# A change to a kernel

A Trainium2 kernel in raw Bass. Each change is traced through the code before it is run; then its result is given, and at the end why.

## The inputs

From the reference program:

~~~python
D_MODEL = 1024
BATCH = 1
SEQ = 512
DEPTH = 2
GRID_W = 64
Q_BLOCK = 128
N_BRANCHES = 4
BRANCH_WIDTH = 256
A_Q_HEADS = 4
A_KV_HEADS = 2
A_HEAD_DIM = 64
ROPE_THETA = 10000.0
SSM_HEADS = 4
SSM_HEAD_DIM = 64
SSM_GROUPS = 2
SSM_STATE = 128
SSM_CONV = 5
SSM_CHUNK = 128
DIFF_HEADS = 4
DIFF_QK_DIM = 32
DIFF_V_DIM = 64
REL_BUCKETS = 32
REL_MAX_DIST = 128
SGU_GROUPS = 4
SGU_GROUP_DIM = 64
SGU_CHUNK = 128
N_EXPERTS = 16
EC_CAPACITY = 2
D_FF_EXPERT = 1024
PLE_DIM = 256
EPS = 1e-6
IN_SIZES = (
    A_Q_HEADS * A_HEAD_DIM, A_KV_HEADS * A_HEAD_DIM, A_KV_HEADS * A_HEAD_DIM,
    SSM_HEADS * SSM_HEAD_DIM, SSM_HEADS * SSM_HEAD_DIM,
    SSM_GROUPS * SSM_STATE, SSM_GROUPS * SSM_STATE, SSM_HEADS, SSM_HEADS,
    DIFF_HEADS * 2 * DIFF_QK_DIM, DIFF_HEADS * 2 * DIFF_QK_DIM, DIFF_HEADS * DIFF_V_DIM,
    2 * SGU_GROUPS * SGU_GROUP_DIM,
)
IN_WIDTH = sum(IN_SIZES)
CONV_CH = SSM_HEADS * SSM_HEAD_DIM + 2 * SSM_GROUPS * SSM_STATE
N_MIXERS = 2
def setup_inputs(seed=0):
    out = dict(first_inputs(seed))
    for name, value in second_inputs(seed + 1).items():
        if name != "x":
            out[name + "_2"] = value
    return out
def setup_inputs(seed=0):
    import zlib
    import numpy as np
    out = dict(_drawn_inputs(seed))
    spreads = {}
    factors = {'g_qnorm': 6.839, 'g_knorm': 6.635, 'd_skip': 2.954, 'g_ple': 3.607, 'ffn_conv_b_2': 2.77}
    for name, (base, spread) in spreads.items():
        noise = np.random.default_rng([zlib.crc32(name.encode()), seed]).standard_normal(out[name].shape)
        drawn = base * np.exp(spread * noise) if base else spread * noise
        out[name] = __import__('jax').numpy.asarray(drawn.astype(out[name].dtype))
    for name, factor in factors.items():
        out[name] = (out[name] * factor).astype(out[name].dtype)
    return out
~~~

## The kernel

This version passes the check below. Parts that the changes do not touch are left out, as marked.

~~~python
import math
from contextlib import ExitStack, contextmanager
import concourse.bass as bass
import numpy as np
from concourse import mybir
F32 = mybir.dt.float32
F32R = mybir.dt.float32r
ALU = mybir.AluOpType
ACT = mybir.ActivationFunctionType
AXX = mybir.AxisListType.X
P = 128
S = 512
D = 1024
TB = S // P
KT = D // P
# ... lines 16 to 18 left out
REL_W = 1024
# ... lines 20 to 36 left out
class Signal:
    def __init__(self, nc, ctx, name):
        self.sem = ctx.enter_context(nc.semaphore(name))
        self.base = 0
        self.made = 0
    def inc(self):
        self.made += 1
        return self.sem, 1
    def dma(self):
        self.made += 16
        return self.sem, 16
    def ge(self, n):
        return self.sem, self.base + n
# ... lines 50 to 81 left out
    def __init__(self, srcs, groups, needs=None, pre_act=None, pre_dve=None):
        self.srcs, self.groups, self.needs, self.pre_act, self.pre_dve = srcs, groups, needs, pre_act, pre_dve
# ... lines 84 to 87 left out
class Ring:
    def __init__(self, v, ctx, size, raw_slots, at=None):
        nc, sig = v.nc, v.sig
        def sb(name, i, dt):
            if at is None:
                return ctx.enter_context(nc.sbuf_tensor(v.name(f"{name}{i}"), [P, size], dt))
# ... lines 94 to 98 left out
        self.loaded = [sig(f"w_loaded{i}") for i in range(raw_slots)]
        self.hi_made, self.lo_made = sig("w_hi_made"), sig("w_lo_made")
        self.hi_start, self.lo_start = self.hi_made.made, self.lo_made.made
        self.tiles, self.due, self.elems, self.summed = 0, {}, {}, {}
# ... lines 103 to 107 left out
    def load(self, sp, n, srcs):
        if n in self.due:
            return
        if n >= self.RAW:
            sp.wait_ge(*self.lo_ready(n - self.RAW))
        s = self.loaded[n % self.RAW]
        for at, src in srcs:
            k, c = src.shape[1:]
            sp.dma_start(self.raw[n % self.RAW][:, at:at + k * c].rearrange("p (k c) -> p k c", k=k), src).then_inc(*s.dma())
        self.due[n], self.elems[n] = s.made, elements(srcs)
# ... lines 118 to 126 left out
    def rest(self, dve, n):
        if n < self.rests:
            return
        self.rests = n + 1
        dve.wait_ge(*self.hi_ready(n))
        e = self.elems[n]
        dve.tensor_tensor(self.w_lo[n % 2][:, 0:e], self.raw[n % self.RAW][:, 0:e], self.w_hi[n % 2][:, 0:e].bitcast(F32),
                          ALU.subtract).then_inc(*self.lo_made.inc())
class Dense:
    def __init__(self, v, ctx, tiles, raw_slots=3, banks=None, at=None, ring=None):
        self.v, self.tiles = v, tiles
        sig = v.sig
        self.ring = ring or Ring(v, ctx, max(t.elems for t in tiles), raw_slots, at)
        self.n0 = self.ring.tiles
        self.ring.tiles += len(tiles)
        self.first, self.flat = [], []
# ... lines 143 to 146 left out
        summed = sig("group_summed")
# ... lines 148 to 150 left out
        self.bank, self.before, last_in = [], [], {}
        for k in range(len(self.flat)):
            bank = banks[k % len(banks)]
# ... lines 154 to 176 left out
    def run(self, pool=None, after_load=None, side=None, lead=None, tail=None, following=()):
        v, tiles, first, flat, ring, n0 = self.v, self.tiles, self.first, self.flat, self.ring, self.n0
        act_n, dve_n, count = self.act_n, self.dve_n, len(self.tiles)
        nc, sig = v.nc, v.sig
        summed, act_took, dve_took = sig("group_summed"), sig("act_took"), sig("dve_took")
# ... lines 182 to 190 left out
        with nc.Block() as block:
# ... lines 192 to 208 left out
            def _(act):
# ... lines 210 to 213 left out
                for n, t in enumerate(tiles):
# ... lines 215 to 220 left out
                    for i, g in enumerate(t.groups):
                        if g.act:
                            act.wait_ge(*summed.ge(first[n] + i + 1))
                            g.act(act, self.bank[first[n] + i]).then_inc(*act_took.inc())
# ... lines 225 to 231 left out
            def _(dve):
# ... lines 233 to 236 left out
                for n, t in enumerate(tiles):
# ... lines 238 to 244 left out
                    for i, g in enumerate(t.groups):
                        if g.dve:
                            k = first[n] + i
                            dve.wait_ge(*summed.ge(k + 1))
                            if act_n[k]:
                                dve.wait_ge(*act_took.ge(act_n[k]))
                            g.dve(dve, self.bank[k]).then_inc(*dve_took.inc())
# ... lines 252 to 264 left out
            def first_tile_by_rows(pe):
# ... lines 266 to 283 left out
                for i, ins in enumerate(last):
                    ins.then_inc(*summed.inc())
            @block.tensor
            def _(pe):
                if lead:
                    lead.pe_start(pe)
                for n, t in enumerate(tiles):
                    if lead and n == lead.tile:
                        lead.pe_before_tile(pe)
                    pe.wait_ge(*ring.lo_ready(n0 + n))
# ... lines 294 to 303 left out
                    for i, g in enumerate(t.groups):
# ... lines 305 to 315 left out
                        last.then_inc(*summed.inc())
# ... lines 317 to 323 left out
class Norm:
    tile = 0
    def __init__(self, v, turn, gains, sq, dense=None, groups=None):
        def sig(name):
            return v.sig(f"{name}{turn}")
        self.v, self.gains, self.sq, self.bank = v, gains, sq, v.ps[7]
        self.squares, self.gathered, self.summed, self.rms, self.rstd, self.rows, self.scaled, self.hi_done, self.lo_done = (
            sig(n) for n in Norm.SIGNALS)
        self.squares_before, self.gathered_before = self.squares.made, self.gathered.made
        self.kt_of = {}
        if dense:
            took = v.sig("dve_took")
            self.kt_of = {k: kt for kt, k in enumerate(groups)}
            self.adds = [(took.sem, took.base + dense.dve_n[k]) for k in groups]
# ... lines 338 to 340 left out
    def squared(self, n):
        return self.squares.sem, self.squares_before + n
    def gathered_to(self, n):
        return self.gathered.sem, self.gathered_before + n
    def square(self, act, kt):
        act.wait_ge(*self.added(kt))
        act.activation(self.sq[:, kt, :], self.v.x[:, kt, :], ACT.Square).then_inc(*self.squares.inc())
    def gather_squares(self, eng):
        for kt in range(1, 6):
            eng.wait_ge(*self.squared(kt + 1))
            if kt >= 2:
                eng.wait_ge(*self.gathered_to(kt - 1))
            eng.tensor_tensor(self.sq[:, 0, :], self.sq[:, 0, :], self.sq[:, kt, :], ALU.add).then_inc(*self.gathered.inc())
    def sums(self, pe):
        pe.wait_ge(*self.gathered_to(5))
        for n, kt in enumerate((0, 6, 7)):
            if n:
                pe.wait_ge(*self.squared(kt + 1))
            for tb in range(TB):
                last = pe.matmul(self.bank[:, tb:tb + 1], self.sq[:, kt, tb * P:(tb + 1) * P], self.v.ones[:, 0:1], start=(n == 0 and tb == 0), stop=(n == 2 and tb == TB - 1))
        last.then_inc(*self.summed.inc())
    def root_table(self, act):
        act.activation(self.v.unused[:], self.v.ones[:, 0:TB], ACT.Sqrt)
    def root(self, act):
        act.wait_ge(*self.summed.ge(1))
        act.activation(self.v.rms[:], self.bank[:, 0:TB], ACT.Sqrt, scale=1.0 / D, bias=self.v.eps[:, 0:1]).then_inc(*self.rms.inc())
    def reciprocal(self, dve):
        dve.wait_ge(*self.rms.ge(1))
        dve.reciprocal(self.v.rstd[:], self.v.rms[:]).then_inc(*self.rstd.inc())
    def spread_to(self, pe, bank, per_token):
        for tb in range(TB):
            last = pe.matmul(bank[:, tb * P:(tb + 1) * P], per_token[:, tb:tb + 1].to_broadcast([P, P]), self.v.ident[:], start=True, stop=True)
        last.then_inc(*self.rows.inc())
    def spread(self, pe):
        pe.wait_ge(*self.rstd.ge(1))
# ... lines 376 to 379 left out
        for kt in range(KT):
# ... lines 381 to 384 left out
        for kt in range(KT):
            dve.wait_ge(*self.hi_done.ge(kt + 1))
            dve.tensor_tensor(v.h_lo[:, kt, :], v.h_plain[:, kt, :], v.h_hi[:, kt, :].bitcast(F32), ALU.subtract).then_inc(*self.lo_done.inc())
    def tail_act(self, act, k):
        kt = self.kt_of.get(k)
        if kt is not None and kt < KT - 1:
            self.square(act, kt)
        elif kt == KT - 1:
            self.root_table(act)
    def tail_pe(self, pe, k):
        pass
    def tail_pool(self, pool):
        self.gather_squares(pool)
    def pool_start(self, pool):
        pass
    def pe_start(self, pe):
        pass
    def act_start(self, act):
        self.square(act, KT - 1)
        self.root(act)
    def dve_start(self, dve):
        self.reciprocal(dve)
    def pe_before_tile(self, pe):
        self.sums(pe)
        self.spread(pe)
    def act_main(self, act):
        v = self.v
        for kt in range(KT):
            act.wait_ge(*self.scaled.ge(kt + 1))
            act.activation(v.h_hi[:, kt, :], v.h_plain[:, kt, :], ACT.Copy).then_inc(*self.hi_done.inc())
    def dve_main(self, dve):
        self.scale(dve)
        self.low(dve)
# ... lines 418 to 423 stand in the diff
        self.second_sum, self.x_gained, self.pair_order = v.sig("second_sum"), v.sig("x_gained"), v.sig("double_norm_order")
    def part(self, pe, kt):
        pe.wait_ge(*self.squared(kt + 1))
        for tb in range(TB):
            last = pe.matmul(self.bank[:, 2 * tb:2 * tb + 2], self.sq[:, kt, tb * P:(tb + 1) * P], self.v.ones_gain[:, kt, :],
                             start=(kt == 0 and tb == 0), stop=(kt == KT - 1 and tb == TB - 1))
        return last
    def tail_pe(self, pe, k):
        kt = self.kt_of.get(k)
        if kt:
            self.part(pe, kt - 1)
    def tail_pool(self, pool):
        pass
    def sum_of(self, i):
        return self.bank[:, 0:2 * TB].rearrange("p (b c) -> p b c", c=2)[:, :, i]
    def act_start(self, act):
        v = self.v
        self.square(act, KT - 1)
        act.wait_ge(*self.summed.ge(1))
        act.activation(v.rms[:], self.sum_of(0), ACT.Sqrt, scale=1.0 / D, bias=v.eps[:, 0:1]).then_inc(*self.rms.inc())
        act.wait_ge(*self.second_sum.ge(1))
        act.activation(v.rms2[:], v.rstd2[:], ACT.Sqrt, scale=1.0 / D, bias=v.eps[:, 0:1]).then_inc(*self.rms.inc())
    def dve_start(self, dve):
        v = self.v
        order = Order(dve, self.pair_order)
        dve.wait_ge(*self.rms.ge(1))
        order(dve.reciprocal(v.rstd[:], v.rms[:]))
        order(dve.tensor_tensor(v.rstd2[:], v.rstd[:], v.rstd[:], ALU.mult))
        dve.tensor_tensor(v.rstd2[:], v.rstd2[:], self.sum_of(1), ALU.mult).then_inc(*self.second_sum.inc())
        dve.wait_ge(*self.rms.ge(2))
        order(dve.reciprocal(v.rstd2[:], v.rms2[:]))
        dve.tensor_tensor(v.rstd2[:], v.rstd2[:], v.rstd[:], ALU.mult).then_inc(*self.rstd.inc())
    def pe_before_tile(self, pe):
        self.part(pe, KT - 1).then_inc(*self.summed.inc())
        pe.wait_ge(*self.rstd.ge(1))
        self.spread_to(pe, self.bank, self.v.rstd2)
        self.spread_to(pe, self.v.ps[6], self.v.rstd)
# ... lines 461 to 463 left out
        for kt in kts:
            dve.scalar_tensor_tensor(out=v.x[:, kt, :], in0=v.x[:, kt, :], scalar=v.gains[:, 48 + kt:49 + kt], in1=v.ps[6][:],
                                     op0=ALU.mult, op1=ALU.mult).then_inc(*self.x_gained.inc())
def last_norm(v, norm):
    nc, sig = v.nc, v.sig
    ready, stored = sig("out_ready"), sig("out_stored")
    with nc.Block() as block:
        @block.sync
        def _(sp):
            for kt in range(KT):
                sp.wait_ge(*ready.ge(kt + 1))
                sp.dma_start(v.out[kt * P:(kt + 1) * P, :], v.x[:, kt, :]).then_inc(*stored.dma())
# ... lines 476 to 480 left out
        def _(dve):
            norm.dve_start(dve)
            dve.wait_ge(*norm.rows.ge(1))
# ... lines 484 to 490 left out
def h_slices(v, kt, c0=0, n=S):
# ... lines 492 to 496 left out
def tokens_out(v, tb, cols, n, act=None, dve=None):
# ... lines 498 to 505 left out
    tiles = []
# ... lines 507 to 513 left out
class SmallValues:
    def __init__(self, v, layer):
        self.v, self.layer = v, slice(layer, layer + 1)
        self.cols_loaded, self.prods, self.exps = v.sig("cols_loaded"), v.sig("lambda_sums"), v.sig("lambda_exps")
    def load(self, sp):
        v = self.v
        sp.dma_start(v.cols[:], v.io["cols"][self.layer, :, :].rearrange("a p c -> p (a c)")).then_inc(*self.cols_loaded.dma())
        sp.dma_start(v.w_router[:], v.io["w_router"][self.layer, :, :].rearrange("a (k p) e -> p (a k) e", p=P)).then_inc(*self.cols_loaded.dma())
# ... lines 522 to 524 left out
    def wire(self, tiles):
        tiles[2].pre_dve, tiles[3].pre_act, tiles[4].pre_dve = self.dve_sums, self.act, self.dve_lambda
    def act(self, act):
        v, c, prods, exps = self.v, self.v.col, self.prods, self.exps
        act.wait_ge(*prods.ge(2))
        act.activation(v.small[:, 2:3], v.small[:, 0:1], ACT.Exp).then_inc(*exps.inc())
        act.activation(v.small[:, 3:4], v.small[:, 1:2], ACT.Exp).then_inc(*exps.inc())
        act.activation(v.expa[:], c("a_log"), ACT.Exp).then_inc(*exps.inc())
    def dve_sums(self, dve):
        v, c, prods = self.v, self.v.col, self.prods
        order = Order(dve, v.sig("dve_order"))
        dve.wait_ge(*self.cols_loaded.ge(32))
        lv = c("lam_vec")
        for i in range(2):
            order(dve.tensor_tensor(v.lam_tmp[:], lv[:, i * 64:i * 64 + 32], lv[:, i * 64 + 32:i * 64 + 64], ALU.mult))
            dve.tensor_reduce(v.small[:, i:i + 1], v.lam_tmp[:], AXX, ALU.add).then_inc(*prods.inc())
            dve.wait_ge(*prods.ge(i + 1))
        dve.tensor_scalar(v.gq[:], c("g_q"), 64.0 ** -0.5, None, ALU.mult)
        dve.tensor_scalar(v.gdiff[:], c("g_diff"), c("lam_init")[:, 1:2], None, ALU.mult)
        at = COLS["conv_w"][0]
        dve.tensor_scalar(v.conv_half[:], v.cols[:, at:at + 36], 0.5, None, ALU.mult)
    def dve_lambda(self, dve):
        v, c = self.v, self.v.col
        order = Order(dve, v.sig("dve_order"))
        dve.wait_ge(*self.exps.ge(3))
        order(dve.tensor_tensor(v.small[:, 4:5], v.small[:, 3:4], v.small[:, 2:3], ALU.subtract))
        order(dve.tensor_tensor(v.neg_lam[:], v.small[:, 4:5], c("lam_init")[:, 0:1], ALU.subtract))
# ... lines 552 to 612 stand in the diff
            (19, 20, 21, 22, 23), (20, 21, 22, 23, 24))
    GQA = tuple((26 + 2 * u, 27 + 2 * u, 28 + 2 * u, 29 + 2 * u, 30 + 2 * u) for u in range(8))
    CONV = (21, 22, 25, 26, 27, 29)
    CONV_GATE = (22, 23, 26, 27, 29, 30)
    SSM = (52, 56, 60, 64)
    def __init__(self, v):
        nc, sig = v.nc, v.sig
        K = 1024
        def place(name, shape, at, dt=F32):
            return nc.alloc_sbuf_tensor_at(v.name(name), shape, dt, offset=v.layer_base + at)
        self.v, self.sig = v, sig
        self.br_hi, self.br_lo = place("branch_hi", [P, 8, S], 0, F32R), place("branch_lo", [P, 8, S], 16 * K, F32R)
        xbc_at = 32 * K
        z_at = xbc_at + 6 * (S + 4) * 4
        acc_at = z_at + 4 * K
        gate_at = acc_at + 16 * K
        e_at = gate_at + 6 * K
        self.xbc, self.z = place("xbc", [P, 6, S + 4], xbc_at), place("z", [P, 2, S], z_at)
        self.acc = place("merged", [P, KT, S], acc_at)
        self.gate = [place(f"gate{i}", [P, S], gate_at + 2 * K * i) for i in range(3)]
        self.m_hi, self.m_lo = place("merged_hi", [P, KT, S], e_at, F32R), place("merged_lo", [P, KT, S], e_at + 16 * K, F32R)
        self.uv = place("uv", [P, 4, S], xbc_at)
        self.ws, self.bs = place("w_spatial_t", [P, 4, P], xbc_at + 8 * K), place("b_spatial", [P, 2, P], xbc_at + 10 * K)
        self.v_tok = place("v_tok", [P, TB, 256], z_at)
        self.rel = place("rel_bias", [P, 4, 896], acc_at)
# ... lines 638 to 653 left out
        self.sq = [place("squares0", [P, S], 6 * K), place("squares1", [P, S], z_at), place("squares2", [P, S], z_at + 2 * K)]
# ... lines 655 to 666 left out
    def order(self, eng, ins):
        s = self.sig("mixer_order")
        ins.then_inc(*s.inc())
        eng.wait_ge(s.sem, s.made)
    def pe_mid(self, pe, slot):
        for u, (_, _, _, second, out) in enumerate(self.DIFF):
            if out == slot:
                self.values(pe, "diff", u, self.dval, slice(0, 4))
        for u, (_, _, _, second, out) in enumerate(self.DIFF):
            if second == slot:
                self.turn(pe, "diff", u, 1)
        for u, (_, _, _, second, out) in enumerate(self.GQA):
            if out == slot:
                self.values(pe, "gqa", u, self.val, None)
        for u, (_, _, _, second, out) in enumerate(self.GQA):
# ... lines 682 to 690 left out
        for kind, units in (("diff", self.DIFF), ("gqa", self.GQA)):
# ... lines 692 to 736 left out
        for kind, units in (("diff", self.DIFF), ("gqa", self.GQA)):
# ... lines 738 to 794 left out
        for u, (at, norm, _, _, _) in enumerate(self.DIFF):
            if at == slot:
                self.diff_maxima(dve, u)
        for u, (at, norm, _, _, _) in enumerate(self.DIFF):
            if norm == slot:
                self.diff_normalise(dve, u)
        for u, (at, norm, _, _, out) in enumerate(self.GQA):
# ... lines 802 to 841 left out
    def pool(self, pool):
        sig = self.sig
# ... lines 844 to 849 left out
        for j in range(4):
            g, d = divmod(j, 2)
            for i in range(2):
# ... lines 853 to 855 left out
                pool.tensor_tensor(self.steps[i][:], self.strict[:, d:d + 1, :].to_broadcast([P, TB, P]),
                                   self.dta[:, :, at:at + 1].to_broadcast([P, TB, P]), ALU.mult).then_inc(*sig("decay_steps_ready").inc())
# ... lines 858 to 862 left out
    def roots(self, act, name, n, width, tiles, banks):
        summed, logs, rstd = (self.sig(name + s) for s in ("_summed", "_logs", "_rstd"))
# ... lines 865 to 1145 left out
    def ssm_x_copy(self, act):
        act.wait_ge(*self.sig("gqa_taken").ge(2))
        for i in range(2):
            act.wait_ge(*self.sig("ssm_x_turned").ge(i + 1))
            act.activation(self.x_tok[:, :, i * P:(i + 1) * P], self.v.ps[4 + i][:].rearrange("p (b c) -> p b c", b=TB), ACT.Copy).then_inc(*self.sig("ssm_x_copied").inc())
# ... lines 1151 to 1155 left out
    def ssm_b_copy(self, act):
        for g in range(2):
            act.wait_ge(*self.sig("ssm_b_turned").ge(g + 1))
            act.activation(self.b_tok[:, :, g * P:(g + 1) * P], self.v.ps[6 + g][:].rearrange("p (b c) -> p b c", b=TB), ACT.Copy).then_inc(*self.sig("ssm_b_copied").inc())
# ... lines 1160 to 1168 left out
    def ssm_sums(self, pe):
# ... lines 1170 to 1174 left out
        pe.matmul(self.v.ps[3][:, 32:64], self.v.ones[:], self.dta[:], start=True, stop=True).then_inc(*self.sig("decay_sums").inc())
# ... lines 1176 to 1178 left out
    def ssm_operands(self, dve, j):
# ... lines 1180 to 1183 left out
        dve.tensor_tensor(self.gm[:].rearrange("p (b l) -> p b l", b=TB), self.v.ps[2][:].rearrange("p (b l) -> p b l", b=TB),
                          self.v.tri[:, d:d + 1, :].to_broadcast([P, TB, P]), ALU.mult).then_inc(*self.sig("g_masked").inc())
# ... lines 1186 to 1237 left out
    def ssm_carry(self, dve, j):
# ... lines 1239 to 1242 left out
        src, prev = self.v.ps[7], self.prev
# ... lines 1244 to 1311 left out
    def y_high(self, act):
        for g in range(2):
            act.wait_ge(*self.sig("y_scaled").ge(g + 1))
            act.activation(self.branch(1, g)[0], self.y[g][:], ACT.Copy).then_inc(*self.sig("y_hi").inc())
# ... lines 1316 to 1320 left out
def mixer_first(v):
    w_in = v.io["w_in"][v.layer, :, :].rearrange("a k n -> (a k) n")
    return [[(0, w_rows(w_in, at, 256))] for at in (CU, CV)]
def mixer(v, lead, turn):
    nc, sig, layer = v.nc, v.sig, v.layer
# ... lines 1326 to 1349 left out
    tiles = [features(CU, [gelu_to(m.uv[:, b, :]) for b in range(2)]), features(CV, [gelu_to(m.uv[:, 2 + b, :]) for b in range(2)]),
             features(CDQ, [scaled_query(b) for b in range(2)]), features(CDK, [copy_to(m.dk[:, b, :]) for b in range(2)]),
             Tile([(0, w_rows(w_in, CDV, 256))], [tokens_out(v, tb, 256, 256, copy_to(m.dval[:, tb, :])) for tb in range(TB)]),
             features(CQ, [copy_to(m.q[:, b, :]) for b in range(2)]),
             Tile([(0, w_rows(w_in, CKV, 256))], [features_out(v, 0, 256, copy_to(m.kf[:]))] + [
                 Group([(h_slices(v, kt, tb * P, P), (kt * 256 + P, P)) for kt in range(KT)], P, copy_to(m.val[:, tb, :])) for tb in range(TB)])]
# ... lines 1356 to 1358 left out
    tiles.append(features(CZ, [(z_tanh(b), z_gate(b)) for b in range(2)]))
# ... lines 1360 to 1376 left out
        for blk in range(8):
            gate = features_out(v, 0, P, gate_tanh(i))
            proj = Group([((8 * P + kc * P, P), (m.br_hi[:, 2 * n + kc, :], m.br_lo[:, 2 * n + kc, :])) for kc in range(2)], S, None, merge(i, n, blk))
            proj.needs = branch_done[n] if blk == 0 else None
            tiles.append(Tile([(0, w_rows(w_gate, n * D + blk * P, P)), (8 * P, w_rows(w_br, blk * P, P, k0=n * 256, kt=2))], [gate, proj]))
            i += 1
    gate_groups = sum(len(t.groups) for t in tiles)
    gate_adds = sum(g.dve is not None for t in tiles for g in t.groups)
# ... lines 1385 to 1395 stand in the diff
            sp.dma_start(m.cos[:], v.io["c_cos"]).then_inc(*sig("rope_tables").dma())
            sp.dma_start(m.sin[:], v.io["c_sin"]).then_inc(*sig("rope_tables").dma())
            sp.dma_start(m.strict[:], v.io["c_strict"]).then_inc(*sig("ssm_tables").dma())
        first = n - (len(tiles) - 3)
        if first == 0:
            sp.wait_ge(*sig("group_summed").ge(gate_groups))
        if first >= 0:
# ... lines 1403 to 1408 stand in the diff
    for t, n in ((12, 3), (20, 2), (28, 0), (36, 1)):
        tiles[t].groups[1].needs = {3: sig("sgu_lo"), 2: sig("diff_lo"), 0: sig("gqa_taken"), 1: sig("y_lo")}[n].ge(2)
    after = Norm(v, turn, None, v.h_plain, dense, range(len(dense.flat) - KT, len(dense.flat)))
    dense.run(after_load=side_loads, side=m, pool=m.pool, lead=lead, tail=after)
    return loads, after
def expert_ring(v):
    nc = v.nc
    size = 4 * D * 4
    K = 1024
# ... lines 1418 to 1420 left out
class ExpertLoads:
    NT, RING, EARLY = 12, 9, 4
    def __init__(self, v):
        self.v, self.ring = v, expert_ring(v)
        self.landed = v.expert_landed
    def tile(self, g):
        return self.ring[g % self.RING]
    def issue(self, sp, g):
# ... lines 1429 to 1431 left out
        w = v.io["w_exp_" + ("gate", "up", "down")[m]][v.layer, pair * 2 + e, kh * S:(kh + 1) * S, :]
        s = self.landed[g % self.RING]
        sp.dma_start(self.tile(g)[:], w.rearrange("a (k p) n -> p (a k) n", p=P)).then_inc(s.sem, 16)
    def here(self, g):
        s = self.landed[g % self.RING]
        return s.sem, s.base + 16 * (g // self.RING + 1)
def moe(v, loads, norm, small):
    nc, sig = v.nc, v.sig
# ... lines 1440 to 1444 left out
    with ctx:
        def sb(name, shape, dt=F32):
            return ctx.enter_context(nc.sbuf_tensor(v.name(name), shape, dt))
# ... lines 1448 to 1454 left out
        onehot, onehot_t = sb("gather", [P, TB, P]), [sb(f"scatter{i}", [P, S], F32R) for i in range(2)]
        affp = sb("affinity_pair", [P, TB, 2])
        weight = [sb(f"slot_weight{i}", [P, 1]) for i in range(2)]
        xe = sb("gathered", [P, KT, P])
# ... lines 1459 to 1468 left out
        oh, gathered, xe_taken = sig("onehot_made"), sig("rows_gathered"), sig("rows_taken")
# ... lines 1470 to 1475 left out
        def at(s, i, n):
            return s.sem, base[s] + i * per[s] + n
        def scatter_bank(i, k):
            return v.ps[6 + k % 2] if i < NP - 1 else v.ps[4 + k % 4]
        with nc.Block() as block:
            @block.sync
            def _(sp):
                for g in range(loads.EARLY, RING):
                    if g == 5:
                        sp.wait_ge(*norm.summed.ge(1))
# ... lines 1486 to 1493 left out
            def vector_router(dve):
                order = Order(dve, sig("dve_order"))
                dve.tensor_tensor(wr_g[:], v.w_router[:], g_col.unsqueeze(2).to_broadcast([P, KT, NE]), ALU.mult).then_inc(*wr_ready.inc())
                norm.reciprocal(dve)
                dve.wait_ge(*norm.rstd.ge(1))
# ... lines 1499 to 1502 left out
                dve.tensor_tensor(lg[:], lg[:], few[:, 0, :].unsqueeze(2).to_broadcast([P, TB, NE]), ALU.add).then_inc(*shifted.inc())
# ... lines 1504 to 1506 left out
                dve.tensor_tensor(aff[:], aff[:], few[:, 2, :].unsqueeze(2).to_broadcast([P, TB, NE]), ALU.mult).then_inc(*normed.inc())
# ... lines 1508 to 1518 left out
            def vector_pick(dve, i):
# ... lines 1520 to 1525 left out
                dve.tensor_copy(affp[:], aff[:, :, 2 * i:2 * i + 2]).then_inc(oh.sem, 1)
            def vector_weight(dve, i):
                dve.wait_ge(*at(w_sum, i, 1))
                dve.tensor_copy(weight[i % 2][0:64, :], v.ps[5][0:64, 0:1])
                dve.tensor_copy(weight[i % 2][64:128, :], v.ps[5][64:128, 1:2]).then_inc(w_ready.sem, 1)
            def vector_add(dve, i):
                for k in range(8):
                    dve.wait_ge(*at(sc_sum, i, k + 1))
                    xt = v.x[:, k, :]
                    dve.tensor_tensor(xt, xt, scatter_bank(i, k)[:], ALU.add).then_inc(sc_taken.sem, 1)
            def vector_pair(dve, i):
# ... lines 1537 to 1540 left out
                for h in range(2):
                    dve.wait_ge(*at(g_act, i, h + 1))
                    dve.wait_ge(*(at(front, i, 2) if h == 0 else at(used, i, 8)))
                    dve.tensor_tensor(act_sb[:, h, :], act_sb[:, h, :], v.ps[2 * h + 1][:], ALU.mult).then_inc(h_ready.sem, 1)
# ... lines 1545 to 1547 left out
                for h in range(2):
                    dve.wait_ge(*(at(front, i, 3) if h == 0 else at(used, i, NT)))
                    ps, part = v.ps[6 + h][:].rearrange("p (k s) -> p k s", s=P), slice(4 * h, 4 * h + 4)
                    dve.tensor_scalar(ye_hi[:, part, :], ps, weight[i % 2][:], None, ALU.mult).then_inc(y_high.sem, 1)
                    dve.wait_ge(*at(y_high, i, h + 1))
                    dve.scalar_tensor_tensor(out=ye_lo[:, part, :], in0=ps, scalar=weight[i % 2][:], in1=ye_hi[:, part, :].bitcast(F32),
                                             op0=ALU.mult, op1=ALU.subtract).then_inc(y_ready.sem, 1)
            def scalar_router(act):
# ... lines 1556 to 1561 left out
                act.activation(aff_t[0], v.ps[5][0:NE, :], ACT.Copy).then_inc(*t_copied.inc())
                act.wait_ge(*norm.rstd.ge(1))
                for n in range(8):
                    tb, h = divmod(n, 2)
                    act.wait_ge(*x_turned.ge(n + 1))
                    act.activation(xs[:, tb, h * S:(h + 1) * S], x_bank(n)[:], ACT.Copy, scale=v.rstd[:, tb:tb + 1]).then_inc(*xs_ready.inc())
            def scalar_pick_rows(act, i, q):
                act.wait_ge(*at(gathered, i, q + 1))
# ... lines 1570 to 1572 left out
                last.then_inc(xe_taken.sem, 1)
            def scalar_pick_scatter(act, i):
                act.wait_ge(*at(oh_turned, i, 1))
                act.activation(onehot_t[i % 2][:], v.ps[4][:], ACT.Copy).then_inc(oh_t_ready.sem, 1)
            def scalar_turned(act, i, h):
                act.wait_ge(*at(h_turned, i, h + 1))
                act.activation(hid_t[:, h * 4:(h + 1) * 4, :], v.ps[2 * h][:].rearrange("p (k s) -> p k s", s=P), ACT.Copy).then_inc(h_taken.sem, 1)
            def scalar_pair(act, i):
                for h in range(2):
                    act.wait_ge(*(at(front, i, 1) if h == 0 else at(used, i, 4)))
                    act.activation(act_sb[:, h, :], v.ps[2 * h][:], ACT.Silu).then_inc(g_act.sem, 1)
# ... lines 1584 to 1618 left out
            def tensor_gather(pe, i, q):
# ... lines 1620 to 1627 left out
                last.then_inc(gathered.sem, 1)
            def tensor_pick_scatter(pe, i):
# ... lines 1630 to 1632 left out
                last.then_inc(oh_turned.sem, 1)
# ... lines 1634 to 1636 left out
                last.then_inc(w_sum.sem, 1)
            def tensor_weights(pe, i, m, kh, lhs, banks):
# ... lines 1639 to 1641 left out
                for h in range(2):
# ... lines 1643 to 1646 left out
                    if kh == 1 and h == 0:
                        mm.then_inc(front.sem, 1)
                mm.then_inc(used.sem, 2)
            def tensor_turn_hidden(pe, i, h):
# ... lines 1651 to 1653 left out
                last.then_inc(h_turned.sem, 1)
# ... lines 1655 to 1716 left out
        small.added = lambda kt: at(sc_taken, NP - 1, kt + 1)
        small.scatter = lambda pe: tensor_scatter(pe, NP - 1, range(8))
        small.add = lambda dve: vector_add(dve, NP - 1)
    sig.stage_end()
class PleStart(Norm):
    tile = 1
    def __init__(self, v, turn):
        super().__init__(v, turn, v.gain("g_ple"), v.h_plain)
        nc, K = v.nc, 1024
        def place(name, shape, at, dt=F32):
            return nc.alloc_sbuf_tensor_at(v.name(name), shape, dt, offset=v.layer_base + at * K)
        self.p_t, self.p_hi, self.p_lo = place("p_t", [P, 2, S], 4), place("p_hi", [P, 2, S], 8, F32R), place("p_lo", [P, 2, S], 12, F32R)
        self.loaded, self.p_high = v.sig("p_loaded"), v.sig("p_hi_made")
        w_ple = v.io["w_ple"][v.layer, :, :].rearrange("a k n -> (a k) n")
        self.first = [[(0, w_rows(w_ple, 0, D, kt=2))]]
# ... lines 1732 to 1754 left out
    def pe_before_tile(self, pe):
        pass
    def act_start(self, act):
        for kt in range(KT):
            self.square(act, kt)
        self.root_table(act)
# ... lines 1761 to 1763 left out
    def dve_start(self, dve):
        self.add(dve)
# ... lines 1766 to 1768 left out
def late_values(v):
    loaded = v.sig("cols_loaded")
    def load(sp, n):
        if n == 2:
            for t, src in ((v.cols2, "cols2"), (v.chunk_tri, "c_chunk_tri"), (v.chunk_mask, "c_chunk_mask")):
                sp.dma_start(t[:], v.io[src]).then_inc(*loaded.dma())
        if n == 4:
            sp.wait_ge(*loaded.ge(48))
    return load
def ple(v, lead, turn, following, next_norm):
    nc, sig, layer = v.nc, v.sig, v.layer
    def place(name, shape, at):
        return nc.alloc_sbuf_tensor_at(v.name(name), shape, F32, offset=v.layer_base + at * 1024)
    products, sq = place("p_products", [P, KT, S], 16), place("ple_squares", [P, KT, S], 50)
# ... lines 1783 to 1790 left out
    tiles = [Tile(lead.first[0], [Group([((kc * D + kt * P, P), (lead.p_hi[:, kc, :], lead.p_lo[:, kc, :])) for kc in range(2)], S, copy_to(products[:, kt, :]))
                                  for kt in range(KT)])]
# ... lines 1793 to 1796 left out
    after = next_norm(sq, dense, range(KT, 2 * KT))
# ... lines 1798 to 1805 left out
def ffn(v, layer, lead, following, next_gain, turn):
    nc, sig = v.nc, v.sig
# ... lines 1808 to 1811 left out
    with ExitStack() as ctx:
        def sb(name, dt=F32):
            return ctx.enter_context(nc.sbuf_tensor(v.name(name), [P, S], dt))
# ... lines 1815 to 1868 left out
        for kind, s in order:
# ... lines 1870 to 1877 left out
        tiles = [{"g": gates, "v": vals, "d": downs}[kind][s] for kind, s in order]
        for n, (kind, s) in enumerate(order):
# ... lines 1880 to 1882 left out
        after = Norm(v, turn, next_gain, v.h_plain, dense, range(len(dense.flat) - KT, len(dense.flat)))
        dense.run(lead=lead, tail=after, following=following)
        return after
class ForgettingAttention:
    def __init__(self, v, ctx, dense_done):
        nc, sig = v.nc, v.sig
        def sb(name, shape, dt=F32):
            return ctx.enter_context(nc.sbuf_tensor(v.name(name), shape, dt))
# ... lines 1891 to 1922 left out
    def act(self, act, slot):
        for u in self.at_step(slot, 0):
            self.exps(act, u)
        for u in self.at_step(slot, 2):
            self.copies(act, u)
        for u in self.at_step(slot, 3):
            if self.units[u][2] == TB - 1:
                self.take_high(act, u)
# ... lines 1931 to 2013 left out
def fox(v, lead, following, next_gain, turn):
    nc, sig = v.nc, v.sig
    w, w_out = v.io["att_w_in_2"][0], v.io["att_w_out_2"][0]
    H = 16
    c = v.col2
    scratch = nc.dram_tensor("forget_scratch", [H, S], F32, kind="Internal").ap()
    with ExitStack() as ctx:
        tiles = []
# ... lines 2022 to 2069 left out
        tiles[1].pre_act, tiles[1].pre_dve = constants_r, gain(range(0, 4))
        tiles[2].pre_act, tiles[2].pre_dve = forget_logs, gain(range(4, 8), forget_sums)
        tiles[3].needs, tiles[4].needs = lead.x_gained.ge(8), constants.ge(2)
# ... lines 2073 to 2087 left out
        after = Norm(v, turn, next_gain, v.h_plain, dense, range(len(dense.flat) - KT, len(dense.flat)))
        dense.run(after_load=forget_rows, side=a, lead=lead, tail=after, following=following)
        return after
class GatedRecurrence:
    C, NCH = 64, 8
    def __init__(self, v, ctx, dense_done):
        nc, sig = v.nc, v.sig
        def sb(name, shape, dt=F32):
            return ctx.enter_context(nc.sbuf_tensor(v.name(name), shape, dt))
# ... lines 2097 to 2138 left out
    def act(self, act, slot):
        g, step = self.steps(slot)
        if g is not None:
            if step < 2:
                self.copy_k_state(act, 2 * g + step)
            elif step in (4, 5):
                self.take_out(act, 2 * g + step - 4)
            elif step == 7:
                self.roots(act, g)
            elif step == 9:
                for h in (2 * g, 2 * g + 1):
                    self.take_high(act, h)
        if slot < 40 and slot % 10 == 7:
            self.logs(act, slot // 10)
        if slot < 40 and slot % 10 == 8:
            self.exps(act, slot // 10)
# ... lines 2155 to 2175 left out
    def sums(self, dve, g):
        for i in range(2):
            h = 2 * g + i
            b = self.b_sum[:, i, :]
            dve.wait_ge(*self.log_ok.ge(h + 1))
            self.order(dve, dve.tensor_tensor_scan(b, self.v.chunk_mask[:], b, 0.0, ALU.mult, ALU.add))
            bv = b.rearrange("p (n c) -> p n c", c=self.C)
            if g >= 1:
                dve.wait_ge(*self.kt_ok.ge(h - 1))
            dve.tensor_tensor(self.eend[i][:].rearrange("p (n c) -> p n c", c=self.C), bv[:, :, self.C - 1:self.C].to_broadcast([P, self.NCH, self.C]),
                              bv, ALU.subtract).then_inc(*self.b_ok.inc())
            self.order(dve, dve.tensor_scalar(self.f[:, i, :], self.f[:, i, :], -1.0, 1.0, ALU.mult, ALU.add))
# ... lines 2188 to 2215 left out
        for tb in range(TB):
# ... lines 2217 to 2219 left out
        for tb in range(TB):
# ... lines 2221 to 2228 left out
    def mask(self, dve, h):
# ... lines 2230 to 2232 left out
        dve.tensor_tensor(self.masked[h % 2][:], self.a_ps[:].rearrange("p (b c) -> p b c", b=TB),
                          self.v.chunk_tri[:].unsqueeze(1).to_broadcast([P, TB, P]), ALU.mult).then_inc(*self.m_ok.inc())
# ... lines 2235 to 2266 left out
        for tb in range(TB):
# ... lines 2268 to 2272 left out
    def take_out(self, act, h):
# ... lines 2274 to 2278 left out
        act.activation(self.o[:, i, :], self.o_ps[:], ACT.Copy).then_inc(*self.oc_ok.inc())
    def square_sums(self, pe, h):
        pe.wait_ge(*self.oc_ok.ge(h + 1))
        pe.matmul((self.kt_ps, self.a_ps)[h % 2][:], self.v.ones[:], self.rs[h % 2][:], start=True, stop=True).then_inc(*self.sum_ok.inc())
# ... lines 2283 to 2295 left out
    def take_high(self, act, h):
        act.wait_ge(*self.scaled.ge(h + 1))
        act.activation(self.o_hi[:, h, :], self.o[:, h % 2, :], ACT.Copy).then_inc(*self.hi_taken.inc())
# ... lines 2299 to 2304 left out
    nc, sig = v.nc, v.sig
# ... lines 2306 to 2342 left out
        tiles = []
# ... lines 2344 to 2353 left out
        tiles[0].pre_act, tiles[0].pre_dve = bounds_act, bounds_dve
        dense = Dense(v, None, tiles, banks=v.ps[0:3], ring=v.ring)
        after = Norm(v, turn, next_gain, v.h_plain, dense, range(len(dense.flat) - KT, len(dense.flat)))
        dense.run(side=r, lead=lead, tail=after, following=following)
        return after
def program(nc, io, out):
    v = Env()
    v.nc, v.io, v.out = nc, io, out
# ... lines 2362 to 2367 left out
    with ctx:
        v.sig = Signals(nc, ctx)
        def sb(n, shape, dt=F32):
            return ctx.enter_context(nc.sbuf_tensor(n, shape, dt))
        v.ps = [ctx.enter_context(nc.psum_tensor(f"bank{i}", [P, S], F32)) for i in range(8)]
# ... lines 2373 to 2377 left out
        v.ring = Ring(v, ctx, 8 * 256, 2)
        v.ident, v.blk64, v.ones, v.rot, v.mask = (sb(n, [P, P]) for n in ("identity", "ones_by_64", "ones", "rope_swap", "causal_mask"))
        v.tri = sb("triangles", [P, 2, P])
        v.iota64, v.ones_row, v.eps = sb("iota64", [P, 64]), sb("ones_row", [P, S]), sb("eps", [P, 1])
        v.rms, v.rstd, v.rms2, v.rstd2, v.unused = (sb(n, [P, TB]) for n in ("rms", "rstd", "rms_second", "rstd_second", "unused"))
        v.gains, v.ones_gain, v.gain_pair = sb("gains", [P, 72]), sb("ones_gain_squares", [P, KT, 2]), sb("gain_pair", [P, KT])
        v.gain = lambda n: v.gains[:, 8 * (3 * v.layer.start + ("g_mix", "g_moe", "g_ple").index(n)):8 * (3 * v.layer.start + ("g_mix", "g_moe", "g_ple").index(n)) + 8]
        v.const_loads = [(t[:], io[n]) for t, n in (
            (v.ident, "c_ident"), (v.ones, "c_ones"), (v.blk64, "c_blk64"), (v.rot, "c_rot"), (v.mask, "c_mask"), (v.tri, "c_tri"),
            (v.iota64, "c_iota64"))]
# ... lines 2388 to 2395 left out
        first = ExitStack()
        with first:
            def sb1(n, shape):
                return first.enter_context(nc.sbuf_tensor(n, shape, F32))
# ... lines 2400 to 2410 left out
            for layer in range(DEPTH):
                v.layer = slice(layer, layer + 1)
                if layer == 0:
                    v.small_values = SmallValues(v, 0)
                    with v.sig.part():
                        x_loaded = [v.sig(f"x_loaded{i}") for i in range(4)]
                        lead = StartNorm(v, 0, v.gain("g_mix"), v.h_plain)
                        lead.loaded = [(s.sem, s.made + 16) for s in x_loaded]
                        start_stage(v, lead, x_loaded)
                        v.x_loaded = x_loaded
                with v.sig.part():
                    loads, norm = mixer(v, lead, 1 - layer % 2)
# ... lines 2423 to 2442 left out
def shape_constants():
# ... lines 2444 to 2468 left out
    out["c_onehot"] = np.arange(32)[:, None] == bucket[None, :]
    return {k: np.ascontiguousarray(a, dtype=f32) for k, a in out.items()}
def laid_out(inp):
    f32 = np.float32
    L = DEPTH
    io = {}
    for n in ("w_in", "w_branch", "w_branch_gate", "w_out", "w_router", "w_exp_gate", "w_exp_up", "w_exp_down", "w_ple_gate", "w_ple",
              "att_w_in_2", "att_w_out_2", "hgrn_w_in_2", "hgrn_w_out_2", "ffn_w_up_2", "ffn_w_down_2"):
        io[n] = inp[n]
    io["x_t"] = inp["x"][0].T
# ... lines 2479 to 2485 stand in the diff
    cols = np.zeros((L, P, NCOL), f32)
    def put(n, a):
        at, wd = COLS[n]
        cols[:, :a.shape[1], at:at + wd] = a
    per_layer = [by_block(inp[n])[layer] for layer in range(L) for n in ("g_mix", "g_moe", "g_ple")]
    io["gains"] = np.concatenate(per_layer + [by_block(inp[n].reshape(1, D))[0] for n in ("g_final", "final_norm_g_2", "att_norm_g_2")], 1)
    put("g_q", np.tile(inp["g_qnorm"], (1, 2))[:, :, None])
    put("g_k", np.tile(inp["g_knorm"], (1, 2))[:, :, None])
    put("conv_w", np.transpose(inp["conv_w"].reshape(L, 5, 6, P), (0, 3, 2, 1)).reshape(L, P, 30))
    put("conv_b", by_block(inp["conv_b"]))
    put("d_skip", by_block(np.repeat(inp["d_skip"], 64, axis=1)))
    put("g_ssm", by_block(inp["g_ssm"]))
    put("g_diff", np.tile(inp["g_diff"], (1, 2))[:, :, None])
    put("g_sgu", by_block(inp["g_sgu"]))
    put("dt_bias", np.concatenate([inp["dt_bias_f"], inp["dt_bias_b"]], 1)[:, :, None])
    put("a_log", np.repeat(np.concatenate([inp["a_log_f"], inp["a_log_b"]], 1)[:, None, :], P, axis=1))
    lam = np.concatenate([inp[f"lambda_{n}"] for n in ("q1", "k1", "q2", "k2")], 1)
    put("lam_vec", np.repeat(lam[:, None, :], P, axis=1))
    init = np.array([0.8 - 0.6 * math.exp(-0.3 * i) for i in range(L)])
    put("lam_init", np.repeat(np.stack([init, 1.0 - init], 1)[:, None, :].astype(f32), P, axis=1))
# ... lines 2506 to 2530 left out
~~~

## The check

Each version is built for the chip and then run in the instruction-level simulator with its race detector on. The run must end, and the outputs must be finite and agree with the reference within bounds. A version can fail by a data race, a semaphore race, a deadlock, NaN or inf, wrong values, a read of memory that it has not written, or a refusal by the build. The simulator fills memory that was never written with NaN and refuses most reads of bytes that still belong to an earlier tile.

## Change 1, to the kernel above

~~~diff
--- before.py
+++ after.py
@@ -418,6 +418,28 @@
 class StartNorm(Norm):
     def added(self, kt):
         return self.loaded[kt // 2]
+    def gather_squares(self, dve):
+        for kt in range(1, KT):
+            dve.wait_ge(*self.squared(kt + 1))
+            if kt >= 2:
+                dve.wait_ge(*self.gathered_to(kt - 1))
+            dve.tensor_tensor(self.sq[:, 0, :], self.sq[:, 0, :], self.sq[:, kt, :], ALU.add).then_inc(*self.gathered.inc())
+    def sums(self, pe):
+        pe.wait_ge(*self.gathered_to(KT - 1))
+        for tb in range(TB):
+            last = pe.matmul(self.bank[:, tb:tb + 1], self.sq[:, 0, tb * P:(tb + 1) * P], self.v.ones[:, 0:1], start=(tb == 0), stop=(tb == TB - 1))
+        last.then_inc(*self.summed.inc())
+    def act_start(self, act):
+        pass
+    def dve_start(self, dve):
+        pass
+    def pe_before_tile(self, pe):
+        self.spread_to(pe, self.bank, self.v.rstd)
+    def act_main(self, act):
+        v = self.v
+        super().act_main(act)
+        for i in range(2):
+            act.activation(v.rel_wide[:, i * S:(i + 1) * S], v.ps[3 + i][0:4, :], ACT.Copy).then_inc(*v.sig("rel_copied").inc())
 class DoubleNorm(Norm):
     def __init__(self, v, turn, gains, sq, dense, groups):
         super().__init__(v, turn, gains, sq, dense, groups)
@@ -552,61 +574,52 @@
 def start_stage(v, norm, x_loaded):
     nc, sig = v.nc, v.sig
     W, K = REL_W, 1024
-    scratch = v.rel_scratch = nc.dram_tensor("rel_scratch", [4, P * W], F32, kind="Internal").ap()
+    v.rel_scratch = nc.dram_tensor("rel_scratch", [4, P * W], F32, kind="Internal").ap()
     def place(name, shape, at):
         return nc.alloc_sbuf_tensor_at(name, shape, F32, offset=v.layer_base + at)
-    wide, onehot, table = place("rel_wide", [P, 4, W], 84 * K), place("bucket_onehot", [32, W], 64 * K), place("rel_table", [32, 4, P], 68 * K)
-    tables, loaded, gained, made, copied = (sig(n) for n in ("rel_tables_loaded", "constants_loaded", "gains_loaded", "rel_made", "rel_copied"))
+    v.rel_wide, onehot, table = place("rel_wide", [4, W], 84 * K), place("bucket_onehot", [32, W], 64 * K), place("rel_table", [32, 4], 68 * K)
+    tables, loaded, early, made = sig("rel_tables_loaded"), sig("constants_loaded"), sig("norm_constants_loaded"), sig("rel_made")
     gain_squares = sig("gain_squares")
-    small = v.small_values
     with nc.Block() as block:
         @block.sync
         def _(sp):
             for i in range(4):
                 sp.dma_start(v.x[:, 2 * i:2 * i + 2, :], v.io["x_t"].rearrange("(k p) t -> p k t", p=P)[:, 2 * i:2 * i + 2, :]).then_inc(*x_loaded[i].dma())
-            sp.dma_start(v.gains[:], v.io["gains"]).then_inc(*gained.dma())
-            for dst, src in v.const_loads:
+            first, second = mixer_first(v)
+            v.ring.load(sp, 0, first)
+            for dst, src in v.const_loads[2:]:
                 sp.dma_start(dst, src).then_inc(*loaded.dma())
-            for n, srcs in enumerate(mixer_first(v)):
-                v.ring.load(sp, n, srcs)
-            sp.dma_start(onehot[:], v.io["c_onehot"]).then_inc(*tables.dma())
-            sp.dma_start(table[:], v.io["rel_rep"]).then_inc(*tables.dma())
-            small.load(sp)
-            for h in range(4):
-                sp.wait_ge(*copied.ge(2 * h + 2))
-                sp.dma_start(scratch[h:h + 1, :].rearrange("a (p w) -> p (a w)", w=W), wide[:, h, :]).then_inc(*v.rel_stored.dma())
-            sp.wait_ge(*loaded.ge(16 * len(v.const_loads)))
+            v.ring.load(sp, 1, second)
+            sp.wait_ge(*loaded.ge(16 * len(v.const_loads[2:])))
         @block.tensor
         def _(pe):
             pe.wait_ge(*tables.ge(32))
-            for i in range(8):
-                if i >= 4:
-                    pe.wait_ge(*copied.ge(i - 3))
-                pe.matmul(v.ps[i % 4][:], table[:, i // 2, :], onehot[:, (i % 2) * S:(i % 2 + 1) * S], start=True, stop=True).then_inc(*made.inc())
+            for i in range(2):
+                pe.matmul(v.ps[3 + i][0:4, :], table[:], onehot[:, i * S:(i + 1) * S], start=True, stop=True).then_inc(*made.inc())
+            pe.wait_ge(*early.ge(48))
+            norm.sums(pe)
         @block.scalar
         def _(act):
-            for kt in range(KT - 1):
+            for dst, src in ((table[:], v.io["rel_bias"]), (onehot[:], v.io["c_onehot"])):
+                act.dma_start(dst, src).then_inc(*tables.dma())
+            for dst, src in v.const_loads[0:2] + [(v.gains[:], v.io["gains"])]:
+                act.dma_start(dst, src).then_inc(*early.dma())
+            for kt in range(KT):
                 norm.square(act, kt)
+            norm.root_table(act)
+            norm.root(act)
             v.ring.high(act, 0)
-            for i in range(8):
-                act.wait_ge(*made.ge(i + 1))
-                act.activation(wide[:, i // 2, (i % 2) * S:(i % 2 + 1) * S], v.ps[i % 4][:], ACT.Copy).then_inc(*copied.inc())
-            small.act(act)
-            act.wait_ge(*loaded.ge(16 * len(v.const_loads)))
-            norm.root_table(act)
         @block.vector
         def _(dve):
             order = Order(dve, sig("dve_order"))
             dve.memset(v.eps[:], EPS)
             dve.memset(v.ones_row[:], 1.0)
-            dve.wait_ge(*gained.ge(16))
             order(dve.memset(v.ones_gain[:], 1.0))
+            norm.gather_squares(dve)
+            dve.wait_ge(*early.ge(48))
             dve.tensor_tensor(v.ones_gain[:, :, 1], v.gains[:, 48:56], v.gains[:, 48:56], ALU.mult)
             dve.tensor_tensor(v.gain_pair[:], v.gains[:, 48:56], v.gains[:, 64:72], ALU.mult).then_inc(*gain_squares.inc())
-            norm.gather_squares(dve)
-            v.ring.rest(dve, 0)
-            small.dve_sums(dve)
-            small.dve_lambda(dve)
+            norm.reciprocal(dve)
     sig.stage_end()
 class MixerWork:
     DIFF = ((9, 10, 11, 12, 13), (11, 12, 13, 14, 15), (12, 13, 14, 16, 17), (13, 14, 17, 18, 19), (14, 17, 18, 19, 20), (18, 19, 20, 21, 22),
@@ -1385,11 +1398,15 @@
     tiles += out_tiles(v, v.io["w_out"][layer, :, :].rearrange("a k n -> (a k) n"), m.m_hi, m.m_lo, needs=None)
     loads = ExpertLoads(v)
     def side_loads(sp, n):
+        if n == 2 and v.layer.start == 0:
+            v.small_values.load(sp)
+            sp.wait_ge(*sig("rel_copied").ge(2))
+            sp.dma_start(v.rel_scratch.rearrange("h (p w) -> h p w", w=REL_W), v.rel_wide[:].unsqueeze(1).to_broadcast([4, P, REL_W])).then_inc(*v.rel_stored.dma())
         if n == 2:
             sp.dma_start(m.ws[:], v.io["w_spatial_t"][layer, :, :, :].rearrange("a p g t -> p (a g) t")).then_inc(*sig("sgu_tables").dma())
             sp.dma_start(m.bs[:], v.io["b_spatial_r"][layer, :, :, :].rearrange("a p g t -> p (a g) t")).then_inc(*sig("sgu_tables").dma())
         if n == 3:
-            sp.wait_ge(v.rel_stored.sem, 64)
+            sp.wait_ge(v.rel_stored.sem, 16)
             for h in range(4):
                 src = v.rel_scratch[h:h + 1, 127:127 + P * (REL_W - 1)].rearrange("a (p w) -> p (a w)", w=REL_W - 1)[:, 0:896]
                 sp.dma_start(m.rel[:, h, :], src).then_inc(*sig("rel_loaded").dma())
@@ -1403,6 +1420,8 @@
             loads.issue(sp, first)
         if first == 2:
             loads.issue(sp, 3)
+    if layer.start == 0:
+        v.small_values.wire(tiles)
     dense = Dense(v, None, tiles, banks=v.ps[0:2], ring=v.ring)
     m.dense = dense
     tiles[-4].needs = sig("dve_took").ge(gate_adds)
@@ -2479,7 +2498,7 @@
     io["p_t"] = np.transpose(inp["p"][:, 0], (0, 2, 1))
     io["w_spatial_t"] = np.transpose(inp["w_spatial"], (0, 3, 1, 2))
     io["b_spatial_r"] = np.transpose(np.repeat(inp["b_spatial"].reshape(L, 2, 2, 1, P), 64, axis=3).reshape(L, 2, P, P), (0, 2, 1, 3))
-    io["rel_rep"] = np.repeat(inp["rel_bias"][:, :, None], P, axis=2)
+    io["rel_bias"] = inp["rel_bias"]
     io["w_forget"] = np.pad(inp["att_w_in_2"][0][:, 3072:3088], ((0, 0), (0, P - 16)))
     def by_block(a):
         return np.moveaxis(a.reshape(a.shape[:-1] + (-1, P)), -1, -2)
~~~

### Trace

1. Hunks in order.
 - `StartNorm`: `gather_squares` for kt 1..7 on the vector engine. `sums` is four matmuls into `ps[7]`. `act_start` and `dve_start` become empty, and `pe_before_tile` only spreads `rstd`. `act_main` gains two copies from `ps[3]` and `ps[4]`, partitions 0:4, to `v.rel_wide`, counted on `rel_copied`.
 - `start_stage`: `rel_wide` becomes [4, 1024] at 84 K and `table` becomes [32, 4]. Two table matmuls replace eight. Constants split into `early` (identity, ones, gains, on the scalar queue) and `loaded` (the rest, on sync). Root and reciprocal move here, and the small-value work leaves.
 - `side_loads`: small loads and one broadcast store at n == 2; the `rel_stored` wait goes from 64 to 16.
 - `mixer`: `wire(tiles)` for layer 0.
 - `laid_out`: `rel_rep` becomes `rel_bias`.

2. `gather_squares`. At kt=1 it waits `squared(2)`, which covers squares 0 and 1, and adds sq[1] into sq[0]. At kt=2 it waits `squared(3)` and `gathered_to(1)`. At kt=4 it waits `squared(5)` and `gathered_to(3)`; at kt=7, `squared(8)` and `gathered_to(6)`. Seven increments result. The scalar engine now runs `range(KT)`, so eight squares are made and the last wait is met. `sums` waits `gathered_to(7)`. The chain closes.

3. `sums`: four matmuls into columns 0..3 of `ps[7]`, `start` only at tb=0. The PSUM page says the flagged matmul clears the whole bank's bits on the written quadrants, so the later three overwrite clear columns. One increment on the last makes `summed` 1, and `root` waits `summed.ge(1)`. The order is sound. Its `ones` operand is guarded by `pe.wait_ge(*early.ge(48))`: three DMAs, 3 × 16 = 48, the two `const_loads[0:2]` plus gains. Closed for the tensor engine.

4. Who else reads the `early` constants? The vector engine reads `v.gains` after `dve.wait_ge(*early.ge(48))`, so that is closed. The scalar engine calls `norm.root_table(act)`, which is `act.activation(self.v.unused[:], self.v.ones[:, 0:TB], ACT.Sqrt)`. `StartNorm` does not override it; the diff shows its whole body up to `class DoubleNorm`. So the scalar engine reads `v.ones` columns 0..3.

5. Who orders that read behind the write of `v.ones`? The write is `act.dma_start(dst, src).then_inc(*early.dma())` with (v.ones, c_ones), second of the pair. The scalar stream is: table DMA, onehot DMA, identity DMA, ones DMA, gains DMA, squares 0..7, `root_table`, `root`.
 - Its waits up to `root_table` are only those in `square`: `act.wait_ge(*self.added(kt))`, which is `self.loaded[kt // 2]`, that is `x_loaded[0..3]`, each at 16.
 - Those four are met by sync's x loads, issued on another queue and with no wait on `early`. No transitive path runs from the ones DMA to them.
 - Issue order on the scalar engine itself is not enough. The DMA page of the Trainium skill says data has landed only once the full increment has arrived, and the engine must wait for it. The scalar engine never waits on `early`.
 - The old text had `act.wait_ge(*loaded.ge(16 * len(v.const_loads)))` directly before `norm.root_table(act)`, with ones among those loads. The diff deletes that wait and adds none.
 - Could `root`'s wait on `summed` serve? It implies early ≥ 48 through the tensor engine, but it comes after `root_table`.
 The read and the DMA write of `v.ones` are therefore unordered on every schedule. By time, the 64 KiB load may well land during the eight squares, so the read value may be fine; the destination `v.unused` is a throwaway anyway. The missing order remains: a data race.

6. `root` takes `bias=v.eps[:, 0:1]`, written by `dve.memset(v.eps[:], EPS)`. It waits on `summed`, which follows the seven vector adds, which follow the memset in the vector engine's strict FIFO, with `order(...)` on a later memset in between. That access closes through the chain.

7. Bias matmuls: `table[:]` [32, 4] stationary, `onehot` [32, 512] moving, output [4, 512] = 2 KiB, one bank each in `ps[3]` and `ps[4]`. `tables.ge(32)` matches two DMAs. The inputs come from `rel_bias` with 32 buckets and 4 heads, so the shapes agree. The copies in `act_main` do not wait on `made`, but the matmuls precede `sums` on the tensor engine, where matmuls complete in program order, and the scalar engine waited on `summed` in `root`. Closed.

8. `reciprocal` waits `rms.ge(1)` and writes `rstd` before the stage ends. `spread_to` in the mixer reads it without a wait, across `sig.stage_end()` and the end of the block. What the block's end does is not printed; no finding rests on it.

9. Store: `rel_copied.ge(2)` matches two copies of 512 columns. The source is [4, P, 1024] by broadcast and the destination is `h p w` of [4, P*1024]; the element counts agree. One DMA gives 16, matching `wait_ge(v.rel_stored.sem, 16)`. Does `rel_wide` at 86016..90112 meet other mixer tiles? `m_hi` is 71776..88160 and `m_lo` starts at 88160, both written late; other tiles placed near there are in left-out lines, so this stays open.

10. Small values: `load` at n == 2; `dve_sums` waits `cols_loaded.ge(32)`, met by the two printed DMAs. `wire` puts sums at tile 2, exponentials at tile 3 and lambda at tile 4, in dependency order. `ring.rest(dve, 0)` is gone from the start, but `rest` is guarded by `self.rests`; its mixer caller is left out.

11. Weighing. The certain fault is step 5: the scalar engine's read of `v.ones` in `root_table` against the unawaited DMA into it, met in the first stage and present in any schedule. The open placement question in step 9 comes later and is only possible. With the race detector on, the unordered pair itself is the expected report. The forecast is a data race on `v.ones`.

Verdict before the run: it fails with a data race (chance of passing: 6 in 100).

### Result

The version failed with a data race.

~~~text
RaceCondition: Single-core race (core 0)
READ(ones) without proper synchronization with prior op WRITE(ones) that updates norm_constants_loaded to 32, but this READ only waited on norm_constants_loaded >= 0. The prior op is SDMA packets on HWDGE queue of Activation (qActDynamicHW) engines 0,1,2,3,4,5,6,7,8,9,10,11,12,13,14,15 (#3 on engine 0).
Prior Instruction I-87 : ACT DMACopy out=[dt.float32@ones_set:[[128, 128], [1, 128]]] in=[dt.float32@in_c_ones_set:[[128, 128], [1, 128]]] queue=qActDynamicHW mode=Copy oob_is_err=True cce_op=AluOpType.bypass single_packet=False ant_dge_precooked=True  update:S[norm_constants_loaded]+=16
Current Instruction I-105 : ACT Activation out=[dt.float32@unused_set:[[4, 128], [1, 4]]] in=[dt.float32@ones_set:[[128, 128], [1, 4]], 0, 1, 0] func=ActivationFunctionType.Sqrt 
~~~

## Trying a fix

Step 5 found it: I-105 is `root_table` reading `ones`, I-87 its load, which brings `norm_constants_loaded` to 32 while the scalar engine waited for 0. A scalar wait before that read repairs it; the three loads share the semaphore, so on it only 48 proves this one landed.

~~~diff
--- before.py
+++ after.py
@@ -607,4 +607,5 @@
             for kt in range(KT):
                 norm.square(act, kt)
+            act.wait_ge(*early.ge(48))
             norm.root_table(act)
             norm.root(act)
~~~

The wait counts all three loads on `early`, so the read of `v.ones` follows its write. Those loads are issued earlier in the same stream and depend on nothing later, so the wait cannot deadlock. No increment changes. The remaining risk is a fault that the first one hid: `v.rel_wide` now stays live at 84 K into the mixer, where neighbours in left-out lines may overlap it, and the small-value work has moved. Passing is more likely than not. Chance of passing: 77 in 100.

The patched version passed the check.

The run confirms that the scalar wait for 48 orders the read of `v.ones` behind its load; the patched version was not run on a chip. It cures the fault. It also orders the table warm-up behind the identity and gains loads, which the warm-up does not read, because the three loads share one semaphore. The forecast's possible overlap of `v.rel_wide` with left-out placements did not show in the check.

## Why change 1 failed

The rule that decides the case is on the Trainium skill's DMA page: data has landed only once the full increment has arrived, and having issued the DMA from the same engine does not replace a wait on it. Before the change, the scalar wait on `loaded` for every load of `const_loads` stood directly before `root_table`.

On a chip the read could take stale bytes, but the result goes only to `v.unused`, which no printed line reads; the call serves to bring in the square-root table. Numeric harm is therefore unlikely, and only the checker plainly objects (not run).

The trace in hindsight. Step 5 decided it, and it holds.

Step 9's placement question and step 10's `rest` caller rested on left-out lines, and step 8 on an unprinted block end. The patched version keeps all three unchanged and passes, so in the simulator none of them is a fault that the check reports; that settles nothing about the chip.

To carry over. When constant loads move to another queue under a new semaphore and an engine's old wait is deleted, list every read by that engine, even a throwaway table warm-up, and find the wait before it that implies the full count on the new semaphore, either its own or one that reaches it through another engine's chain; having issued the DMA is no wait.
